# Independent fp32r, bf16 and zero-operand matmuls beside the final normalisation, with two new operand tiles in the FFN pool

A Trainium2 kernel in Tile, reviewed for correctness before it was run.

## The reference

~~~python
import math
import jax, jax.numpy as jnp
from jax import lax
import numpy as np
D_MODEL = 2048
BATCH = 1
SEQ = 256
DEPTH = 1
HEAD_DIM = 128
N_HEADS_A = 8
N_HEADS_B = 8
MIX_WIDTH = (N_HEADS_A + N_HEADS_B) * HEAD_DIM
KV_RANK = 256
IDX_HEADS = 16
IDX_DIM = 64
TOPK_MAX = 256
N_BUCKETS = 32
MAX_DISTANCE = 128
D_FF = 5632
CONV_WIDTH = 3
Q_BLOCK = 128
EPS = 1e-6
COL_SIZES = (
    N_HEADS_A * HEAD_DIM,
    KV_RANK,
    IDX_HEADS * IDX_DIM,
    IDX_DIM,
    IDX_HEADS,
    N_HEADS_B * HEAD_DIM,
    N_HEADS_B * HEAD_DIM,
    N_HEADS_B * HEAD_DIM,
    N_HEADS_B,
)
D_IN = sum(COL_SIZES)
kernel_name = 'hymba_dsa_fox_convffn_layer'
def rmsnorm(x, g):
    xf = x.astype(jnp.float32)
    y = xf * lax.rsqrt(jnp.mean(xf * xf, axis=-1, keepdims=True) + EPS)
    return (y * g.astype(jnp.float32)).astype(x.dtype)
def t5_bucket(n):
    max_exact = N_BUCKETS // 2
    nf = jnp.maximum(n, 1).astype(jnp.float32)
    large = max_exact + (jnp.log(nf / max_exact) / math.log(MAX_DISTANCE / max_exact)
                         * (N_BUCKETS - max_exact)).astype(jnp.int32)
    large = jnp.minimum(large, N_BUCKETS - 1)
    return jnp.where(n < max_exact, n, large)
def to_blocks(a):
    b, l = a.shape[0], a.shape[1]
    a = a.reshape((b, l // Q_BLOCK, Q_BLOCK) + a.shape[2:])
    return jnp.moveaxis(a, 1, 0)
def from_blocks(a):
    a = jnp.moveaxis(a, 0, 1)
    return a.reshape((a.shape[0], a.shape[1] * a.shape[2]) + a.shape[3:])
def dsa_mixer(q, c_kv, q_idx, k_idx, w_idx, w_uk, w_uv, t5_table):
    L = q.shape[1]
    nb = L // Q_BLOCK
    topk = min(TOPK_MAX, L // 4)
    key_pos = jnp.arange(L)
    q_lat = jnp.einsum('bthd,hdr->bthr', q, w_uk)
    def block(args):
        blk, ql, qi, wi = args
        t_pos = blk * Q_BLOCK + jnp.arange(Q_BLOCK)
        causal = key_pos[None, :] <= t_pos[:, None]
        dots = jnp.einsum('bthd,bsd->bths', qi, k_idx).astype(jnp.float32) * (IDX_DIM ** -0.5)
        score = jnp.einsum('bth,bths->bts', wi.astype(jnp.float32) * (IDX_HEADS ** -0.5),
                           jax.nn.relu(dots))
        score = jnp.where(causal[None], score, -jnp.inf)
        _, sel = lax.top_k(score, topk)
        c_sel = jax.vmap(lambda c, i: c[i])(c_kv, sel)
        dist = t_pos[None, :, None] - sel
        valid = dist >= 0
        bias = t5_table[t5_bucket(jnp.maximum(dist, 0))]
        logits = (jnp.einsum('bthr,btkr->bthk', ql, c_sel).astype(jnp.float32) * (HEAD_DIM ** -0.5)
                  + jnp.moveaxis(bias, -1, 2).astype(jnp.float32))
        logits = jnp.where(valid[:, :, None, :], logits, -jnp.inf)
        p = jax.nn.softmax(logits, axis=-1).astype(c_sel.dtype)
        return jnp.einsum('bthk,btkr->bthr', p, c_sel)
    o_lat = from_blocks(lax.map(block, (jnp.arange(nb), to_blocks(q_lat),
                                        to_blocks(q_idx), to_blocks(w_idx))))
    return jnp.einsum('bthr,hrd->bthd', o_lat, w_uv)
def fox_mixer(q, k, v, log_f):
    L = q.shape[1]
    nb = L // Q_BLOCK
    key_pos = jnp.arange(L)
    cum = jnp.cumsum(log_f.astype(jnp.float32), axis=1)
    cum_k = jnp.moveaxis(cum, 1, 2)
    def block(args):
        blk, qb, cq = args
        t_pos = blk * Q_BLOCK + jnp.arange(Q_BLOCK)
        causal = key_pos[None, :] <= t_pos[:, None]
        decay = jnp.moveaxis(cq, 1, 2)[..., None] - cum_k[:, :, None, :]
        logits = jnp.einsum('bthd,bshd->bhts', qb, k).astype(jnp.float32) * (HEAD_DIM ** -0.5) + decay
        logits = jnp.where(causal[None, None], logits, -jnp.inf)
        p = jax.nn.softmax(logits, axis=-1).astype(v.dtype)
        return jnp.einsum('bhts,bshd->bthd', p, v)
    return from_blocks(lax.map(block, (jnp.arange(nb), to_blocks(q), to_blocks(cum))))
def conv_ffn(h, w_up, conv_w, conv_b, w_down):
    L = h.shape[1]
    u = h @ w_up
    up = jnp.pad(u, ((0, 0), (CONV_WIDTH - 1, 0), (0, 0)))
    acc = conv_b
    for j in range(CONV_WIDTH):
        acc = acc + conv_w[j] * up[:, j:j + L]
    gate, val = jnp.split(acc, 2, axis=-1)
    return (jax.nn.silu(gate) * val) @ w_down
def setup_inputs(seed: int = 0) -> dict:
    key = jax.random.key(seed)
    ks = jax.random.split(key, 15)
    f32 = jnp.float32
    n = lambda k, s: jax.random.normal(k, s, f32)
    return {
        'x': n(ks[0], (BATCH, SEQ, D_MODEL)),
        'w_in': n(ks[1], (DEPTH, D_MODEL, D_IN)) * D_MODEL ** -0.5,
        'kv_norm_g': 1.0 + 0.02 * n(ks[2], (DEPTH, KV_RANK)),
        'w_uk': n(ks[3], (DEPTH, N_HEADS_A, HEAD_DIM, KV_RANK)) * KV_RANK ** -0.5,
        'w_uv': n(ks[4], (DEPTH, N_HEADS_A, KV_RANK, HEAD_DIM)) * KV_RANK ** -0.5,
        't5_table': 0.5 * n(ks[5], (N_BUCKETS, N_HEADS_A)),
        'fgate_b': 3.0 + 0.1 * n(ks[6], (DEPTH, N_HEADS_B)),
        'w_o': n(ks[7], (DEPTH, MIX_WIDTH, D_MODEL)) * MIX_WIDTH ** -0.5,
        'norm1_g': 1.0 + 0.02 * n(ks[8], (DEPTH, D_MODEL)),
        'norm2_g': 1.0 + 0.02 * n(ks[9], (DEPTH, D_MODEL)),
        'w_up': n(ks[10], (DEPTH, D_MODEL, 2 * D_FF)) * D_MODEL ** -0.5,
        'conv_w': 0.5 * n(ks[11], (DEPTH, CONV_WIDTH, 2 * D_FF)),
        'conv_b': 0.02 * n(ks[12], (DEPTH, 2 * D_FF)),
        'w_down': n(ks[13], (DEPTH, D_FF, D_MODEL)) * D_FF ** -0.5,
        'final_g': 1.0 + 0.02 * n(ks[14], (D_MODEL,)),
    }
def reference(x, w_in, kv_norm_g, w_uk, w_uv, t5_table, fgate_b, w_o, norm1_g, norm2_g,
              w_up, conv_w, conv_b, w_down, final_g):
    B, L, _ = x.shape
    split_points = [int(s) for s in np.cumsum(COL_SIZES)[:-1]]
    for l in range(DEPTH):
        h = rmsnorm(x, norm1_g[l])
        proj = h @ w_in[l]
        aq, akv, aiq, aik, aiw, bq, bk, bv, bf = jnp.split(proj, split_points, axis=-1)
        c_kv = rmsnorm(akv, kv_norm_g[l])
        o_a = dsa_mixer(aq.reshape(B, L, N_HEADS_A, HEAD_DIM), c_kv,
                        aiq.reshape(B, L, IDX_HEADS, IDX_DIM), aik, aiw,
                        w_uk[l], w_uv[l], t5_table)
        log_f = jax.nn.log_sigmoid(bf.astype(jnp.float32) + fgate_b[l].astype(jnp.float32))
        o_b = fox_mixer(bq.reshape(B, L, N_HEADS_B, HEAD_DIM),
                        bk.reshape(B, L, N_HEADS_B, HEAD_DIM),
                        bv.reshape(B, L, N_HEADS_B, HEAD_DIM), log_f)
        mix = jnp.concatenate([o_a.reshape(B, L, -1), o_b.reshape(B, L, -1)], axis=-1)
        x = x + mix @ w_o[l]
        x = x + conv_ffn(rmsnorm(x, norm2_g[l]), w_up[l], conv_w[l], conv_b[l], w_down[l])
    return rmsnorm(x, final_g)
_drawn_inputs = setup_inputs
def setup_inputs(seed=0):
    import zlib
    import numpy as np
    out = dict(_drawn_inputs(seed))
    spreads = {}
    factors = {'kv_norm_g': 8.0, 'fgate_b': 35.696, 'norm2_g': 4.828, 'conv_b': 4.455, 'final_g': 7.749}
    for name, (base, spread) in spreads.items():
        noise = np.random.default_rng([zlib.crc32(name.encode()), seed]).standard_normal(out[name].shape)
        drawn = base * np.exp(spread * noise) if base else spread * noise
        out[name] = __import__('jax').numpy.asarray(drawn.astype(out[name].dtype))
    for name, factor in factors.items():
        out[name] = (out[name] * factor).astype(out[name].dtype)
    return out
~~~

## The kernel before

This version passed the check below.

~~~python
import math
from contextlib import ExitStack
import numpy as np
import concourse.bass as bass
import concourse.tile as tile
from concourse import mybir
from concourse._compat import with_exitstack
from concourse.masks import make_identity
F32 = mybir.dt.float32
F32R = mybir.dt.float32r
AF = mybir.ActivationFunctionType
ALU = mybir.AluOpType
T = 256
DM = 2048
KT = DM // 128
FF = 5632
FT = FF // 128
EPS = 1e-6
BIG = 1e30
HEADS = 8
NB, MAXD = 32, 128
G1, G2, GF, KVG, FB, CW, CB = 0, 16, 32, 48, 50, 51, 51 + 264
NVEC = CB + 88
NG = CW
SQ, TK, KV, SLE = 3000, 2600, 1500, 0
WARM = 9
SL = 1400
RAW, WB, LOOK = 3, 4, 2
MANUAL = ("PE", "Activation", "DVE", "Pool")
@with_exitstack
def layer(ctx: ExitStack, tc: tile.TileContext, xT: bass.AP, vec: bass.AP, onehot: bass.AP,
          table: bass.AP, win: bass.AP, wkv: bass.AP, wo: bass.AP, wup: bass.AP, wdn: bass.AP,
          out: bass.AP):
    nc = tc.nc
    pe, act, dve, pool = nc.tensor, nc.scalar, nc.vector, nc.gpsimd
    PSUM = bass.MemoryType.PSUM
    const = ctx.enter_context(tc.tile_pool(name="const", bufs=1))
    wpool = ctx.enter_context(tc.tile_pool(name="weights", bufs=1))
    tmp = ctx.enter_context(tc.tile_pool(name="tmp", bufs=2))
    psa = ctx.enter_context(tc.tile_pool(name="psa", bufs=3, space=PSUM))
    psb = ctx.enter_context(tc.tile_pool(name="psb", bufs=5, space=PSUM))
    dram = ctx.enter_context(tc.tile_pool(name="dram", bufs=1, space=bass.MemoryType.DRAM))
    ctx.enter_context(tc.manual_schedule(engines={getattr(mybir.EngineType, e) for e in MANUAL}))
    def f32(ap):
        return ap.bitcast(F32)
    clock = [0.0]
    queue = []
    def step(job):
        try:
            job[0] += next(job[1])
        except StopIteration:
            queue.remove(job)
    def due():
        return min(queue, key=lambda j: j[0])
    def tick(ns):
        clock[0] += ns
        while queue and due()[0] <= clock[0]:
            step(due())
    def advance():
        clock[0] = max(clock[0], due()[0])
        step(due())
    def later(gen, lag=0):
        job = [clock[0] + lag, gen]
        queue.append(job)
        return job
    def finish(*jobs):
        while any(j in queue for j in jobs):
            advance()
    def wait(*jobs):
        while any(j in queue for j in jobs):
            yield 200
    vt = const.tile([128, NVEC], F32, name="vt")
    x_sb = const.tile([128, KT, T], F32, name="x_sb")
    xg = const.tile([128, KT, 2, T], F32R, name="xg")
    ident = const.tile([128, 128], F32, name="ident")
    ones = const.tile([128, 2], F32, name="ones")
    mhalf = const.tile([128, 2], F32, name="mhalf")
    dve.memset(ones, 1.0)
    act.activation(mhalf, ones, AF.Copy, scale=-0.5)
    def split(h, l, src, scale=None, n=T):
        if scale is None:
            act.activation(h, src, AF.Copy)
            yield 250 + n * 0.85
            dve.tensor_sub(l, src, f32(h))
        else:
            act.activation(h, src, AF.Copy, scale=scale)
            yield 250 + n * 0.85
            dve.scalar_tensor_tensor(l, src, scale, f32(h), op0=ALU.mult, op1=ALU.subtract)
        yield 200 + n * 1.1
    class Stream:
        def __init__(self):
            self.loads, self.pieces, self.loaded, self.taken = [], [], 0, 0
            self.ready = {}
        def add(self, src, n, before=None, cuts=None):
            for o in range(0, n, 1024):
                self.pieces.append((len(self.loads), o, min(1024, n - o), before))
            self.loads.append((src, n, cuts))
        def load(self, upto):
            while self.loaded <= min(upto, len(self.loads) - 1):
                src, n, cuts = self.loads[self.loaded]
                raw = wpool.tile([128, 2048], F32, name="raw", bufs=RAW)
                self.loads[self.loaded] = raw
                cuts = cuts or [(0, n, None)]
                for o, e, other in cuts:
                    if other:
                        other()
                    nc.sync.dma_start(raw[:, o:e], src[:, o:e])
                self.loaded += 1
        def prepare(self, i):
            e, o, n, before = self.pieces[i]
            if o == 0:
                self.load(e + RAW - 1)
            wh = wpool.tile([128, 1024], F32R, name="wh", bufs=WB)
            wl = wpool.tile([128, 1024], F32R, name="wl", bufs=WB)
            raw = self.loads[e]
            xs = before(o // 1024) if before else []
            m = 512 if i < 2 else n
            for c in range(0, n, m):
                for k in xs[c // 512:(c + m) // 512]:
                    act.activation(xg[:, k, 0], x_sb[:, k], AF.Copy, scale=vt[:, G1 + k:G1 + k + 1])
                act.activation(wh[:, c:c + m], raw[:, o + c:o + c + m], AF.Copy)
            yield 300 + n * 0.85
            for c in range(0, n, m):
                for k in xs[c // 512:(c + m) // 512]:
                    dve.scalar_tensor_tensor(xg[:, k, 1], x_sb[:, k], vt[:, G1 + k:G1 + k + 1], f32(xg)[:, k, 0],
                                             op0=ALU.mult, op1=ALU.subtract)
                dve.tensor_sub(wl[:, c:c + m], raw[:, o + c:o + c + m], f32(wh)[:, c:c + m])
            self.ready[i] = (wh, wl)
        def take(self):
            i = self.taken
            self.taken += 1
            for n in range(LOOK + 1) if i == 0 else [LOOK]:
                if i + n < len(self.pieces):
                    later(self.prepare(i + n), 0 if i else 1200 * n)
            while i not in self.ready:
                advance()
            return self.ready.pop(i)
    ws = Stream()
    def mac(acc, wh, wl, r, first, last):
        pe.matmul(acc, wh, r, start=first, stop=False, skip_group_check=True)
        pe.matmul(acc[:, 0], wl, r[:, 0], start=False, stop=last, skip_group_check=True)
    def evict(acc, out=None):
        t = tmp.tile([128, T], F32, name="ev_t")
        act.activation(t, acc[:, 1], AF.Copy)
        yield 550
        u = tmp.tile([128, T], F32, name="ev_u", bufs=3) if out is None else out
        dve.tensor_add(u, acc[:, 0], t)
        yield 500
        return u
    def proj(n, rhs):
        acc = psa.tile([128, 2, T], F32, name="acc")
        for k in range(n):
            if k % 8 == 0:
                wh, wl = ws.take()
            c = slice(k % 8 * 128, k % 8 * 128 + 128)
            mac(acc, wh[:, c], wl[:, c], rhs(k), k == 0, k == n - 1)
            tick(325)
        return acc
    def xrhs(k):
        return xg[:, k]
    def square_sums(parts, sqsum, first, last):
        for tt in range(2):
            pe.matmul(parts[tt], sqsum[:, tt * 128:tt * 128 + 128], ones[:, 0:1], start=first, stop=last,
                      skip_group_check=True)
    def sum_banks():
        return [psb.tile([128, 512], F32, name="att")[:, 0:1] for _ in range(2)]
    def token_scale(sqsums, width):
        yield SL
        parts = sum_banks()
        for n, q in enumerate(sqsums):
            square_sums(parts, q, n == 0, n == len(sqsums) - 1)
        yield 700
        r = yield from inverse_root(parts, width)
        return r
    def inverse_root(parts, width):
        v = tmp.tile([128, 2], F32, name="ts_v")
        for tt in range(2):
            dve.tensor_scalar(v[:, tt:tt + 1], parts[tt], 1.0 / width, EPS, op0=ALU.mult, op1=ALU.add)
        yield 200
        r = tmp.tile([128, 2], F32, name="ts_r")
        e = tmp.tile([128, 2], F32, name="ts_e")
        pool.tensor_tensor(r, v, mhalf, op=ALU.pow)
        yield 850
        r2 = tmp.tile([128, 2], F32, name="ts_r2")
        dve.tensor_mul(e, r, r)
        dve.scalar_tensor_tensor(e, v, -0.5, e, op0=ALU.mult, op1=ALU.mult)
        dve.scalar_tensor_tensor(r2, e, 1.5, r, op0=ALU.add, op1=ALU.mult)
        yield 800
        return r2
    def along_free(r):
        yield SL
        ps = psb.tile([128, 512], F32, name="att")
        for tt in range(2):
            pe.matmul(ps[:, tt * 128:tt * 128 + 128], r[:, tt:tt + 1].to_broadcast([128, 128]), ident,
                      start=True, stop=True)
        yield 900
        return ps[:, :T]
    with ExitStack() as mctx:
        mixp = mctx.enter_context(tc.tile_pool(name="mixp", bufs=1))
        mix = mixp.tile([128, 16, 2, T], F32R, name="mix")
        with ExitStack() as actx:
            ap1 = actx.enter_context(tc.tile_pool(name="ap1", bufs=1))
            ap2 = actx.enter_context(tc.tile_pool(name="ap2", bufs=2))
            sq = ap1.tile([128, T], F32, name="sqsum", tag="tm")
            rs1 = ap1.tile([128, 2], F32, name="rs1")
            rb = ap1.tile([128, T], F32, name="rb")
            rbq = ap1.tile([128, T], F32, name="rbq")
            def squares(c):
                s4 = ap1.tile([128, 4, T], F32, name="s4", tag="e0")
                act.activation(s4, x_sb[:, 4 * c:4 * c + 4], AF.Square)
                yield 1200
                p4 = sq if c == 0 else tmp.tile([128, T], F32, name="p4", bufs=1)
                dve.tensor_reduce(p4, s4.rearrange("p k t -> p t k"), axis=mybir.AxisListType.X, op=ALU.add)
                yield 1300
                if c:
                    pool.tensor_add(sq, sq, p4)
                    yield 900
            def norm1():
                yield from wait(*sqjobs)
                r = yield from token_scale([sq], DM)
                dve.tensor_copy(rs1, r)
                ps = yield from along_free(r)
                act.activation(rb, ps, AF.Copy)
                act.activation(rbq, ps, AF.Copy, scale=128.0 ** -0.5)
                yield 900
            sqjobs = []
            def split_x(c):
                def before(n):
                    if n == 1:
                        sqjobs.append(later(squares(c), SQ))
                    return [4 * c + 2 * n, 4 * c + 2 * n + 1]
                return before
            def load_x(a, b):
                def go():
                    if a == 0:
                        nc.sync.dma_start(vt[:, :NG], vec[:, :NG])
                    nc.sync.dma_start(x_sb[:, a:b], xT[:, a:b])
                return go
            ws.add(win[0], 2048, split_x(0), [(0, 512, load_x(0, 1)), (512, 1024, load_x(1, 2)), (1024, 1536, load_x(2, 4)),
                                         (1536, 2048, None)])
            for c in range(1, 4):
                ws.add(win[c], 2048, split_x(c), [(0, 1024, load_x(4 * c, 4 * c + 2)),
                                                     (1024, 2048, load_x(4 * c + 2, 4 * c + 4))])
            for n in range(4, 35):
                if n == 33:
                    ws.add(wkv[0], 1024)
                ws.add(win[n], 2048)
            for pr in range(4):
                ws.add(win[35 + 2 * pr], 2048)
                if pr < 3:
                    ws.add(wkv[pr + 1], 1024)
                ws.add(win[36 + 2 * pr], 2048)
            for n in range(16):
                ws.add(wo[n], 2048)
            for n in range(88):
                ws.add(wup[n], 2048)
            for n in range(16):
                for c in (0, 2048, 4096):
                    m = min(2048, FF - c)
                    ws.add(wdn[n][:, c:c + m], m)
            ws.load(1)
            nc.sync.dma_start(vt[:, NG:], vec[:, NG:])
            make_identity(nc, ident)
            accs = [psa.tile([128, 2, T], F32, name="acc") for _ in range(3)]
            accs.append(psb.tile([128, 2, T], F32, name="att"))
            s = ap1.tile([128, T], F32, name="s")
            kx = ap1.tile([128, 2, 2, T], F32R, name="kx")
            sm = ap1.tile([128, T], F32, name="sm")
            tm = ap1.tile([128, 2, 128], F32, name="tm", tag="tm")
            tn = ap1.tile([128, 2, 8], F32, name="tn")
            nhl = ap1.tile([128, 2, T], F32R, name="nhl")
            dve.memset(f32(nhl), 0.0)
            identr = ap1.tile([128, 192], F32R, name="identr")
            pool.memset(f32(identr), 0.0)
            act.activation(identr[:, 64:192], ident, AF.Copy)
            warm = psb.tile([128, 512], F32, name="att")
            for _ in range(WARM):
                pe.matmul(warm, nhl[:, 0, :128], nhl.rearrange("p a t -> p (a t)"), start=True, stop=True)
            pool.memset(f32(kx), 0.0)
            pool.memset(sm, 0.0)
            def per_token():
                yield SL
                ps = psb.tile([128, 512], F32, name="att")
                for tt in range(2):
                    pe.transpose(ps[:, tt * 128:tt * 128 + 128], sm[:, tt * 128:tt * 128 + 128], ident)
                yield 700
                return ps[:, :256].rearrange("p (a c) -> p a c", a=2)
            def index_keys(acc):
                yield from evict(acc, s)
                yield from wait(n1)
                dve.tensor_mul(s, s, rb)
                yield 500
                dve.scalar_tensor_tensor(sm[64:80], s[64:80], 1.0 / 32.0, rb[64:80], op0=ALU.mult, op1=ALU.mult)
                yield from split(kx[0:64, 0, 0], kx[0:64, 1, 0], s[0:64])
                ps = yield from per_token()
                act.activation(tm, ps, AF.Copy)
                ps = psb.tile([128, 512], F32, name="att")
                pe.matmul(ps, identr[:, 0:128], kx[:, :, 0], start=True, stop=True)
                yield 700
                act.activation(kx[64:128, :, 1], ps[64:128].rearrange("p (a t) -> p a t", a=2), AF.Copy)
                yield 700
            def gates():
                yield from wait(mj)
                G = slice(96, 104)
                gw = ap1.tile([128, 5, T], F32, name="gw", tag="e0")
                z, ab, y, y2, pl = (gw[G, n] for n in range(5))
                e = ab
                P1, P2 = 1000, 900
                pool.tensor_scalar(z, s[G], vt[G, FB:FB + 1], None, op0=ALU.add)
                yield P1
                pool.tensor_scalar(y, z, -1.0, None, op0=ALU.mult)
                yield P1
                dve.tensor_tensor(ab, z, y, op=ALU.min)
                yield P2
                act.activation(e, ab, AF.Exp)
                yield 600
                pool.tensor_scalar(y2, e, 2.0, None, op0=ALU.add)
                yield P1
                dve.reciprocal(y, y2)
                yield 2500
                pool.tensor_mul(y, y, e)
                yield P2
                pool.tensor_mul(y2, y, y)
                yield P2
                pool.tensor_scalar(pl, y2, 2.0 / 17, 2.0 / 15, op0=ALU.mult, op1=ALU.add)
                yield P1
                for n in (13, 11, 9, 7, 5, 3, 1):
                    pool.tensor_mul(pl, pl, y2)
                    yield P2
                    pool.tensor_scalar(pl, pl, 2.0 / n, None, op0=ALU.add)
                    yield P1
                pool.tensor_mul(pl, pl, y)
                yield P2
                pool.tensor_scalar(z, z, -1.0, 0.0, op0=ALU.mult, op1=ALU.max)
                yield P1
                pool.tensor_add(pl, pl, z)
                pool.memset(ab, 1.0)
                yield P1
                dve.tensor_tensor_scan(sm[G], ab, pl, 0.0, ALU.mult, ALU.add)
                yield 900
                yield from split(nhl[:, 0], nhl[:, 1], sm)
                ps = yield from per_token()
                act.activation(tn, ps[:, :, 96:104], AF.Copy)
                yield 600
            av = ap1.tile([128, 4, T], F32, name="av", tag="e1")
            csq = [av[:, 2 + rt] for rt in range(2)]
            cT = ap1.tile([128, 2, 2, T], F32R, name="cT")
            def latent_half(rt, acc):
                yield from evict(acc, av[:, rt])
                yield from wait(n1)
                dve.tensor_mul(av[:, rt], av[:, rt], rb)
                yield 500
                act.activation(csq[rt], av[:, rt], AF.Square)
                yield 550
            def latent():
                yield from wait(*lj)
                r = yield from token_scale(csq, 256)
                rc = yield from along_free(r)
                for rt in range(2):
                    dve.scalar_tensor_tensor(av[:, rt], av[:, rt], vt[:, KVG + rt:KVG + rt + 1], rc,
                                             op0=ALU.mult, op1=ALU.mult)
                    yield 500
                for rt in range(2):
                    yield from split(cT[:, rt, 0], cT[:, rt, 1], av[:, rt])
            tdd = dram.tile([128, HEADS * 384], F32, name="tdd")
            td1 = dram.tile([HEADS, 384], F32, name="td1")
            def t5():
                oh = ap2.tile([NB, 384], F32, name="oh", tag="p")
                nc.sync.dma_start(oh, onehot)
                tb = ap2.tile([NB, HEADS], F32, name="tb", tag="st")
                nc.sync.dma_start(tb, table)
                yield 10000
                ps = psb.tile([128, 512], F32, name="att")
                pe.matmul(ps[:HEADS, :384], tb, oh, start=True, stop=True)
                yield 1000
                td = ap2.tile([HEADS, 384], F32, name="td", tag="p")
                act.activation(td, ps[:HEADS, :384], AF.Copy)
                yield 1000
                nc.sync.dma_start(td1, td)
                nc.sync.dma_start(tdd, bass.AP(tensor=td1.tensor, offset=td1.offset,
                                               ap=[[0, 128], [1, HEADS * 384]]))
            sc = ap1.tile([128, 384], F32, name="sc")
            def causal(t, fill):
                v = t[:, 128:384].rearrange("p (b j) -> p b j", b=2)
                pool.affine_select(v, v, pattern=[[0, 2], [-1, 128]], compare_op=ALU.is_ge, fill=fill,
                                   base=0, channel_multiplier=1)
            def query(acc, scale, box):
                u = None if scale is None else ap2.tile([128, T], F32, name="qf", bufs=3)
                u = yield from evict(acc, u)
                if scale is not None:
                    pool.tensor_mul(u, u, scale)
                    yield 850
                q = ap2.tile([128, 2, T], F32R, name="qk", bufs=4)
                yield from split(q[:, 0], q[:, 1], u)
                box += [q, u]
            def index_scores(i, acc):
                box = []
                yield from query(acc, None, box)
                qi = box[0]
                yield from wait(mj)
                if i:
                    yield from wait(ij[i - 1])
                yield SL
                for tt in (1, 0):
                    nk = 128 + 128 * tt
                    d = psb.tile([128, 512], F32, name="att")
                    dv = d[:, :2 * nk].rearrange("p (a k) -> p a k", a=2)
                    ts = slice(tt * 128, tt * 128 + 128)
                    pe.matmul(dv, qi[:, 0, ts], kx[:, 0, :, :nk], start=True, stop=False)
                    pe.matmul(dv, qi[:, 0, ts], kx[:, 1, :, :nk], start=False, stop=False)
                    pe.matmul(dv, qi[:, 1, ts], kx[:, 0, :, :nk], start=False, stop=True)
                    yield 300 + 2.7 * nk
                    rl = ap2.tile([128, 512], F32, name="rl", tag="kk", bufs=4)
                    act.activation(rl[:, :2 * nk], d[:, :2 * nk], AF.Relu)
                    yield 350 + 1.7 * nk
                    o = sc[:, 0:256] if tt else sc[:, 256:384]
                    for a in range(2):
                        w = tm[:, tt, 64 + 2 * i + a:65 + 2 * i + a]
                        r = rl[:, a * nk:a * nk + nk]
                        if i == 0 and a == 0:
                            dve.tensor_scalar(o, r, w, None, op0=ALU.mult)
                        else:
                            dve.scalar_tensor_tensor(o, r, w, o, op0=ALU.mult, op1=ALU.add)
            wk = ap1.tile([128, 384], F32, name="wk")
            m8 = ap1.tile([128, 16], F32, name="m8")
            mb = wk
            def topk():
                yield from wait(*ij)
                yield 800
                causal(sc, -3e38)
                yield 1000
                for r in range(8):
                    for tt in (1, 0):
                        c = slice(0, 256) if tt else slice(256, 384)
                        src = wk if r else sc
                        dve.max(m8[:, tt * 8:tt * 8 + 8], src[:, c])
                        dve.match_replace(wk[:, c], m8[:, tt * 8:tt * 8 + 8], src[:, c], -3e38)
                        yield TK
                dve.tensor_tensor(mb, wk, sc, op=ALU.is_equal)
                dve.tensor_scalar(mb, mb, -BIG, None, op0=ALU.mult)
            def head(q, k, comb, v, col, slot, slack):
                (q, qf), (k, kf), (v, vf) = q, k, v
                yield slack
                lg = psb.tile([128, 512], F32, name="att")
                pe.matmul(lg[:, 0:128], qf[:, 0:128], kf[:, 0:128], start=True, stop=True)
                o = lg[:, T:2 * T]
                pe.matmul(o, q[:, 0, 128:], k[:, 0], start=True, stop=False)
                pe.matmul(o, q[:, 0, 128:], k[:, 1], start=False, stop=False)
                pe.matmul(o, q[:, 1, 128:], k[:, 0], start=False, stop=True)
                yield 900
                p = ap2.tile([128, 384], F32, name="p")
                st = ap2.tile([128, 8], F32, name="st")
                parts = ((0, 256, 256, 0), (1, 0, 128, 256))
                for i, o, n, w in parts:
                    dve.tensor_tensor_reduce(out=p[:, w:w + n], in0=lg[:, o:o + n], in1=comb[:, w:w + n],
                                             op0=ALU.add, op1=ALU.min, scale=-1.0, scalar=3e38,
                                             accum_out=st[:, i:i + 1])
                yield 500
                for i, o, n, w in parts:
                    act.activation(p[:, w:w + n], p[:, w:w + n], AF.Exp, bias=st[:, i:i + 1], scale=-1.0,
                                   accum_out=st[:, 2 + i:3 + i])
                yield 1150
                dve.reciprocal(st[:, 4:6], st[:, 2:4])
                dve.tensor_scalar(p[:, 0:256], p[:, 0:256], st[:, 4:5], None, op0=ALU.mult)
                dve.tensor_scalar(p[:, 256:384], p[:, 256:384], st[:, 5:6], None, op0=ALU.mult)
                yield 900 + slack
                tp = psb.tile([128, 512], F32, name="att")
                for dst, s_ in ((0, 256), (128, 0), (256, 128)):
                    pe.transpose(tp[:, dst:dst + 128], p[:, s_:s_ + 128], ident)
                yield 950
                pt = ap1.tile([128, 2, 256], F32R, name="pt", tag=f"e{slot % 2}")
                ptf = ap2.tile([128, 128], F32, name="ptf")
                act.activation(pt[:, 0], tp[:, :256], AF.Copy)
                act.activation(ptf, tp[:, 256:384], AF.Copy)
                yield 500
                dve.tensor_sub(pt[:, 1], tp[:, :256], f32(pt)[:, 0])
                yield 500 + slack
                o = psb.tile([128, 512], F32, name="att")
                c = slice(col, col + 128)
                for n, (a, b) in enumerate(((0, 0), (0, 1), (1, 0))):
                    pe.matmul(o[:, :T], v[:, a, c], pt[:, b], start=(n == 0), stop=False, skip_group_check=True)
                pe.matmul(o[:, 128:T], vf[:, c], ptf, start=False, stop=True, skip_group_check=True)
                yield 900
                yield from split(mix[:, slot, 0], mix[:, slot, 1], o[:, :T])
            def keys_values(wh, wl, box):
                wh, wl = (w.rearrange("p (a m c) -> p a m c", a=2, m=2) for w in (wh, wl))
                os_ = []
                for hh in range(2):
                    c = slice(hh * 128, hh * 128 + 128)
                    o = psb.tile([128, 512], F32, name="att")
                    n = 0
                    for rt in range(2):
                        for w, b in ((wh, 0), (wh, 1), (wl, 0)):
                            pe.matmul(o[:, :T], w[:, 0, rt, c], cT[:, rt, b], start=(n == 0), stop=(n == 5))
                            n += 1
                    yield 900
                    t = ap2.tile([128, 2, T], F32R, name="kk", tag="kk", bufs=4)
                    tf = ap2.tile([128, 128], F32, name="kf", bufs=4)
                    box.append((t, tf))
                    yield from split(t[:, 0], t[:, 1], o[:, :T])
                    act.activation(tf, o[:, :128], AF.Copy)
                o = psb.tile([128, 512], F32, name="att")
                for tt in range(2):
                    ts = slice(tt * 128, tt * 128 + 128)
                    n = 0
                    for rt in range(2):
                        for w, b in ((wh, 0), (wh, 1), (wl, 0)):
                            pe.matmul(o[:, tt * T:tt * T + T], cT[:, rt, b, ts], w[:, 1, rt, :],
                                      start=(n == 0), stop=(n == 5))
                            n += 1
                yield 1600
                v = ap2.tile([128, 2, 256], F32R, name="v")
                vf = ap2.tile([128, 256], F32, name="vf")
                box.append((v, vf))
                act.activation(vf, o[:, T:], AF.Copy)
                yield from split(v[:, 0], v[:, 1], o[:, :T])
            later(t5(), 6000)
            for c in range(4):
                if c < 3:
                    for n in range(2):
                        wh, wl = ws.take()
                        for j in range(2):
                            for f in range(4):
                                w = slice((4 * j + f) * 128, (4 * j + f) * 128 + 128)
                                k = 4 * c + 2 * n + j
                                mac(accs[f], wh[:, w], wl[:, w], xg[:, k], k == 0, False)
                                tick(325)
                else:
                    p = [ws.take(), ws.take()]
                    n1 = later(norm1())
                    for f, js in ((0, (0, 1)), (1, (0, 1)), (0, (2, 3)), (1, (2, 3)), (2, range(4)), (3, range(4))):
                        for j in js:
                            wh, wl = p[j // 2]
                            w = slice((j % 2 * 4 + f) * 128, (j % 2 * 4 + f) * 128 + 128)
                            mac(accs[f], wh[:, w], wl[:, w], xg[:, 12 + j], False, j == 3)
                            tick(325)
                        if 3 not in js:
                            continue
                        if f == 0:
                            mj = later(index_keys(accs[0]))
                            later(gates(), 1000)
                        elif f == 3:
                            ij = [later(index_scores(0, accs[3]))]
                        else:
                            lj = (lj if f == 2 else []) + [later(latent_half(f - 1, accs[f]))]
            lat = later(latent(), 1000)
            for i in range(1, 8):
                ij.append(later(index_scores(i, proj(KT, xrhs))))
            tk = later(topk())
            def values(accs, v):
                act.activation(v[1], accs[1][:, 0], AF.Copy, scale=rs1[:, 1:2])
                yield from split(v[0][:, 0], v[0][:, 1], accs[0][:, 0], rs1[:, 0:1])
            def decay(cb, h):
                nk = psb.tile([128, 512], F32, name="att")
                sel = identr[:, 160 + h:161 + h].to_broadcast([128, 128])
                pe.matmul(nk[:, :T], sel, nhl[:, 0], start=True, stop=False)
                pe.matmul(nk[:, :T], sel, nhl[:, 1], start=False, stop=True)
                yield 500
                for tt, w, n in ((1, 0, 256), (0, 256, 128)):
                    dve.tensor_scalar(cb[:, w:w + n], nk[:, :n], tn[:, tt, h:h + 1], None, op0=ALU.subtract)
                yield 800
                causal(cb, -BIG)
            def head_b(acc, qbox, qjob, cb, djob, v, vjob, col, slot):
                box = []
                yield from query(acc, rb, box)
                yield from wait(qjob, djob, vjob)
                yield from head(qbox, box, cb, v, col, slot, SL)
            for pr in range(4):
                accs = [psa.tile([128, 2, T], F32, name="acc") for _ in range(2)]
                for k in range(KT):
                    if k % 4 == 0:
                        wh, wl = ws.take()
                    c = slice(k % 4 * 256, k % 4 * 256 + 256)
                    for tt in range(2):
                        ts = slice(tt * 128, tt * 128 + 128)
                        a = accs[tt][:, 0]
                        pe.matmul(a, xg[:, k, 0, ts], wh[:, c], start=(k == 0), stop=False)
                        pe.matmul(a, xg[:, k, 0, ts], wl[:, c], start=False, stop=False)
                        pe.matmul(a, xg[:, k, 1, ts], wh[:, c], start=False, stop=(k == KT - 1))
                        tick(327)
                v = (ap2.tile([128, 2, 256], F32R, name="v"), ap2.tile([128, 256], F32, name="vf"))
                vjob = later(values(accs, v))
                for hh in range(2):
                    h = 2 * pr + hh
                    cb = ap2.tile([128, 384], F32, name="comb")
                    djob = later(decay(cb, h), 1000)
                    if h == 7:
                        finish(lat)
                        kv = []
                        kvjob = later(keys_values(*ws.take(), kv), KV)
                    acc = proj(KT, xrhs)
                    qbox = []
                    qjob = later(query(acc, rbq, qbox))
                    acc = proj(KT, xrhs)
                    later(head_b(acc, qbox, qjob, cb, djob, v, vjob, hh * 128, h))
            def bias(cb, h):
                for w, n, j in ((0, 256, 0), (256, 128, 128)):
                    nc.sync.dma_start(cb[:, w:w + n], bass.AP(
                        tensor=tdd.tensor, offset=tdd.offset + h * 384 + 127 + j, ap=[[HEADS * 384 - 1, 128], [1, n]]))
                yield 4000
                pool.tensor_add(cb, cb, mb)
            def head_a(acc, cb, bjob, kv, kvjob, hh, slot):
                box = []
                yield from query(acc, rbq, box)
                yield from wait(bjob, kvjob)
                yield from head(box, kv[hh], cb, kv[2], hh * 128, slot, SL if slot < 14 else SLE)
            finish(tk)
            jobs = []
            for pr in range(4):
                for hh in range(2):
                    h = 2 * pr + hh
                    cb = ap2.tile([128, 384], F32, name="comb")
                    bjob = later(bias(cb, h))
                    acc = proj(KT, xrhs)
                    jobs.append(later(head_a(acc, cb, bjob, kv, kvjob, hh, 8 + h)))
                    if hh == 0 and pr < 3:
                        kv2 = []
                        kvjob2 = later(keys_values(*ws.take(), kv2), 2500)
                kv, kvjob = kv2, kvjob2
            wo_accs = [psa.tile([128, 2, T], F32, name="acc") for _ in range(2)]
            last = []
            for o in range(2):
                for k in range(14):
                    if k % 8 == 0:
                        wh, wl = ws.take()
                    c = slice(k % 8 * 128, k % 8 * 128 + 128)
                    if k > 7:
                        finish(jobs[k - 8])
                    mac(wo_accs[o], wh[:, c], wl[:, c], mix[:, k], k == 0, False)
                    tick(325)
                last.append((wh, wl))
            for k in (14, 15):
                finish(jobs[k - 8])
                for o, (wh, wl) in enumerate(last):
                    c = slice((k - 8) * 128, (k - 7) * 128)
                    mac(wo_accs[o], wh[:, c], wl[:, c], mix[:, k], False, k == 15)
                    tick(325)
        ssq = const.tile([128, T], F32, name="ssq")
        def residual(o, acc, up):
            u = yield from evict(acc)
            x = x_sb[:, o]
            dve.tensor_add(x, x, u)
            yield 500
            if up:
                yield from split(xg[:, o, 0], xg[:, o, 1], x, vt[:, G2 + o:G2 + o + 1])
            q = tmp.tile([128, T], F32, name="p4", bufs=1)
            act.activation(ssq if o == 0 else q, x, AF.Square)
            yield 550
            if o:
                pool.tensor_add(ssq, ssq, q)
                yield 850
            if not up:
                dve.tensor_scalar(x, x, vt[:, GF + o:GF + o + 1], None, op0=ALU.mult)
        xj = [later(residual(o, wo_accs[o], True), 200 * o) for o in range(2)]
        for o in range(2, 16):
            xj.append(later(residual(o, proj(KT, lambda k: mix[:, k]), True)))
    with ExitStack() as fctx:
        fp = fctx.enter_context(tc.tile_pool(name="fp", bufs=1))
        fw = fctx.enter_context(tc.tile_pool(name="fw", bufs=2))
        rb2 = fp.tile([128, T], F32, name="rb2")
        def norm2():
            yield from wait(*xj)
            r = yield from token_scale([ssq], DM)
            ps = yield from along_free(r)
            act.activation(rb2, ps, AF.Copy)
            yield 550
        n2 = later(norm2())
        g = fp.tile([128, FT, 2, T], F32R, name="g")
        us = [fp.tile([128, T + 2], F32, name=f"us{n}") for n in range(2)]
        for u in us:
            pool.memset(u[:, 0:2], 0.0)
        def conv(f, acc, gate):
            s_ = yield from evict(acc)
            yield from wait(n2)
            u = us[f % 2]
            pool.tensor_mul(u[:, 2:], s_, rb2)
            yield 850
            c = fw.tile([128, T], F32, name=f"conv{f % 2}", bufs=2 - f % 2)
            act.activation(c, u[:, 2:], AF.Identity, scale=vt[:, CW + 3 * f + 2:CW + 3 * f + 3],
                           bias=vt[:, CB + f:CB + f + 1])
            yield 550
            for j in (1, 0):
                dve.scalar_tensor_tensor(c, u[:, j:j + T], vt[:, CW + 3 * f + j:CW + 3 * f + j + 1], c,
                                         op0=ALU.mult, op1=ALU.add)
            yield 900
            if gate is None:
                act.activation(c, c, AF.Silu)
                yield 550
                boxes[f].append(c)
            else:
                gj, gbox = gate
                yield from wait(gj)
                pool.tensor_mul(c, gbox[0], c)
                yield 850
                yield from split(g[:, f // 2, 0], g[:, f // 2, 1], c)
        boxes = {}
        gj = []
        def hrhs(k):
            finish(xj[k])
            return xg[:, k]
        for i in range(FT):
            boxes[2 * i] = []
            gate = later(conv(2 * i, proj(KT, hrhs), None))
            gj.append(later(conv(2 * i + 1, proj(KT, hrhs), (gate, boxes[2 * i]))))
        def grhs(k):
            finish(gj[k])
            return g[:, k]
        oj = []
        for o in range(15):
            oj.append(later(residual(o, proj(FT, grhs), False)))
        acc = psa.tile([128, 2, T], F32, name="acc")[:, 0]
        for k in range(FT):
            if k % 8 == 0:
                wh, wl = ws.take()
            w = slice(k % 8 * 128, k % 8 * 128 + 128)
            pe.matmul(acc, wh[:, w], g[:, k, 0], start=(k == 0), stop=False)
            pe.matmul(acc, wh[:, w], g[:, k, 1], start=False, stop=False)
            pe.matmul(acc, wl[:, w], g[:, k, 0], start=False, stop=(k == FT - 1))
            tick(327)
            if k == FT - 8:
                finish(*oj)
                parts = sum_banks()
                square_sums(parts, ssq, True, False)
        x = x_sb[:, 15]
        dve.tensor_add(x, acc, x)
        q = tmp.tile([128, T], F32, name="p4", bufs=1)
        dve.tensor_mul(q, x, x)
        square_sums(parts, q, False, True)
        box = []
        def norm3():
            r = yield from inverse_root(parts, DM)
            ps = yield from along_free(r)
            box.append(ps)
        n3 = later(norm3())
        dve.tensor_scalar(x, x, vt[:, GF + 15:GF + 16], None, op0=ALU.mult)
        finish(n3)
        rb3 = box[0]
        for a, b in ((0, 1), (1, 2), (2, 4), (4, 8), (8, 12), (12, 16)):
            dve.tensor_tensor(x_sb[:, a:b], rb3[:, None, :].to_broadcast([128, b - a, T]), x_sb[:, a:b], op=ALU.mult)
            nc.sync.dma_start(out[:, a:b], x_sb[:, a:b])
def _bucket(n):
    n = np.asarray(n)
    ex = NB // 2
    nf = np.maximum(n, 1).astype(np.float32)
    large = ex + (np.log(nf / np.float32(ex)) / np.float32(math.log(MAXD / ex))
                  * np.float32(NB - ex)).astype(np.int32)
    return np.where(n < ex, n, np.minimum(large, NB - 1))
def _layout(i):
    f = lambda n: np.asarray(i[n])
    asc = np.ascontiguousarray
    def tiles(w, n):
        k, c = w.shape
        return asc(w.reshape(k // 128, 128, c // n, n).transpose(2, 1, 0, 3).reshape(c // n, 128, k // 128 * n))
    def cols(v):
        return v.reshape(-1, 128).T
    w = f("w_in")[0]
    cut = np.cumsum([1024, 256, 1024, 64, 16, 1024, 1024, 1024])
    aq, akv, aiq, aik, aiw, bq, bk, bv, bf = np.split(w, cut, axis=1)
    misc = np.zeros((DM, 128), np.float32)
    misc[:, 0:64], misc[:, 64:80], misc[:, 96:104] = aik, aiw, bf
    bqt, bkt = tiles(bq, 128), tiles(bk, 128)
    bvt = tiles(bv, 256).reshape(4, 128, 2, 2048).transpose(0, 2, 1, 3)
    aiqt = tiles(aiq, 128)
    first = np.concatenate([tiles(misc, 128), tiles(akv, 128), aiqt[:1]])
    first = first.reshape(4, 128, 4, 4, 128).transpose(2, 1, 3, 0, 4).reshape(4, 128, 2048)
    parts = [first, aiqt[1:]]
    for p in range(4):
        parts += [bvt[p], bqt[2 * p:2 * p + 1], bkt[2 * p:2 * p + 1], bqt[2 * p + 1:2 * p + 2], bkt[2 * p + 1:2 * p + 2]]
    parts.append(tiles(aq, 128))
    win = asc(np.concatenate(parts))
    uk = f("w_uk")[0].reshape(4, 2, 128, 2, 128).transpose(0, 4, 3, 1, 2)
    uv = f("w_uv")[0].reshape(4, 2, 2, 128, 128).transpose(0, 3, 2, 1, 4)
    wkv = asc(np.stack([uk, uv], axis=2).reshape(4, 128, 1024))
    wo = f("w_o")[0]
    wo = tiles(np.concatenate([wo[1024:], wo[:1024]]), 128)
    def pairs(a):
        s = a.shape[:-1]
        return np.swapaxes(a.reshape(s + (2, FT, 128)), -3, -2).reshape(s + (2 * FF,))
    wup = tiles(pairs(f("w_up")[0]), 128)
    wdn = tiles(f("w_down")[0], 128)
    vec = np.zeros((128, NVEC), np.float32)
    vec[:, G1:G1 + 16], vec[:, G2:G2 + 16], vec[:, GF:GF + 16] = (
        cols(f("norm1_g")[0]), cols(f("norm2_g")[0]), cols(f("final_g")))
    vec[:, KVG:KVG + 2] = cols(f("kv_norm_g")[0])
    vec[96:104, FB] = f("fgate_b")[0]
    vec[:, CW:CW + 264] = pairs(f("conv_w")[0]).reshape(3, 88, 128).transpose(2, 1, 0).reshape(128, 264)
    vec[:, CB:CB + 88] = cols(pairs(f("conv_b")[0]))
    dist = np.maximum(255 - np.arange(384), 0)
    onehot = (np.arange(NB)[:, None] == _bucket(dist)[None]).astype(np.float32)
    xT = asc(f("x")[0].T.reshape(KT, 128, T).transpose(1, 0, 2))
    return {"xT": xT, "vec": vec, "onehot": onehot, "table": asc(f("t5_table")), "win": win, "wkv": wkv,
            "wo": wo, "wup": wup, "wdn": wdn}
def kernel(**inputs):
    import concourse.bacc as _bacc
    import concourse.tile as _tile
    from concourse.bass_utils import run_bass_kernel_spmd as _run
    arrays = _layout(inputs)
    nc = _bacc.Bacc("TRN2", target_bir_lowering=False, num_devices=1)
    args = [nc.dram_tensor(n, a.shape, mybir.dt.from_np(a.dtype), kind="ExternalInput").ap()
            for n, a in arrays.items()]
    args.append(nc.dram_tensor("out", (128, KT, T), F32, kind="ExternalOutput").ap())
    with _tile.TileContext(nc) as tc:
        layer(tc, *args)
    r = _run(nc, [arrays], core_ids=[0])
    got = r.results[0]["out"]
    return np.ascontiguousarray(got.transpose(2, 1, 0).reshape(1, T, DM))
~~~

## The change

After the last down-projection, four groups of six matmuls go to a separate PSUM tile while the last normalisation and stores run. They cover fp32r weights against `g`, bf16 against bf16, fp32r weights against a zero tile, and fp32r weights against `xg`. A bf16 copy of part of `g` (`gb`) and a zero tile (`zz`) supply the extra operands. Nothing reads the PSUM result, so the layer's outputs stay as they were.

~~~diff
--- before.py
+++ after.py
@@ -707,8 +707,12 @@
             return g[:, k]
         oj = []
         for o in range(15):
             oj.append(later(residual(o, proj(FT, grhs), False)))
+        gb = fp.tile([128, 640], mybir.dt.bfloat16, name="gb")
+        act.activation(gb, f32(g)[:, 0:2].rearrange("p k a t -> p (k a t)")[:, 0:640], AF.Copy)
+        zz = fp.tile([128, 256], F32R, name="zz")
+        dve.memset(f32(zz), 0.0)
         acc = psa.tile([128, 2, T], F32, name="acc")[:, 0]
         for k in range(FT):
             if k % 8 == 0:
                 wh, wl = ws.take()
@@ -734,8 +738,17 @@
         n3 = later(norm3())
         dve.tensor_scalar(x, x, vt[:, GF + 15:GF + 16], None, op0=ALU.mult)
         finish(n3)
         rb3 = box[0]
+        spare = psb.tile([128, 512], F32, name="att")
+        for j in range(6):
+            pe.matmul(spare, wh[:, j * 128:j * 128 + 128], g[:, j], start=True, stop=True)
+        for j in range(6):
+            pe.matmul(spare, gb[:, 0:128], gb[:, 128:640], start=True, stop=True)
+        for j in range(6):
+            pe.matmul(spare[:, :256], wh[:, j * 128:j * 128 + 128], zz, start=True, stop=True)
+        for j in range(6):
+            pe.matmul(spare, wh[:, j * 128:j * 128 + 128], xg[:, j], start=True, stop=True)
         for a, b in ((0, 1), (1, 2), (2, 4), (4, 8), (8, 12), (12, 16)):
             dve.tensor_tensor(x_sb[:, a:b], rb3[:, None, :].to_broadcast([128, b - a, T]), x_sb[:, a:b], op=ALU.mult)
             nc.sync.dma_start(out[:, a:b], x_sb[:, a:b])
 def _bucket(n):
~~~

## The check

The check is the build for the chip, then a run in the instruction-level simulator with its race detector on. The run must end, and the outputs must be finite and agree with the reference within bounds. The ways it can end:

A. it passes
B. a data race: two accesses to the same memory (SBUF, PSUM or DRAM) that nothing orders, a PSUM bank conflict among them
C. a semaphore race: a wait that different increments can meet, or an increment or clear that is not ordered with a wait and can change what the wait sees
D. deadlock or hang: instructions wait on each other for ever, whether the build finds the cycle, the simulator stops, or the run times out
E. NaN or inf turns up in an output or on the way
F. wrong values: finite, but they differ from the reference by more than the check allows
G. a read of memory that was never written or still holds another tile's data, or an access out of bounds
H. the build refuses the kernel: no space, an operand or instruction that the hardware rules do not allow, or a check of the builder such as low-precision accumulation
I. the chip stops the program with an error

## The review, before the run

**SBUF space, the largest risk.** `gb` and `zz` are new tags in `fp`, which is open together with `const`, `weights`, `tmp` and `fw`. The sums below are bytes per partition, each slot rounded up to 32.
- `const`: `vt` 1632, `x_sb` 16384, `xg` 32768, `ident` 512, `ones` and `mhalf` 64, `ssq` 1024. Sum 52384.
- `weights`: `raw` 3×8192, `wh` 4×4096, `wl` 4×4096. Sum 57344.
- `tmp`: `ev_t` 2048, `ev_u` 3072, the four `ts_*` tags 256, `p4` 1024. Sum 6400.
- `fp` before: `rb2` 1024, `g` 44·2·256·4 = 90112, `us0` and `us1` 2112. Sum 93248.
- `fw`: `conv0` twice and `conv1` once. Sum 3072.

The old total is 212448. The Trainium skill's SBUF page gives 224 KiB active less 16 KiB of descriptor scratch, about 208 KiB or 212992 bytes. That leaves 544 bytes.

`gb` needs 640·2 = 1280 and `zz` needs 256·4 = 1024. The new total is 214752, which is 1760 bytes over. No pool that is still open can give bytes back: `mixp`, `ap1` and `ap2` have already closed.

The attention phase is a cross-check on the limit. It holds the same 116128 of `const`, `weights` and `tmp`, plus `mix` 32768, `ap1` about 28576 and `ap2` about 34880. That is about 212352, again just under 212992. Two phases packed to the same ceiling, and `bufs=2 - f % 2` leaving `conv1` a single buffer, suggest the limit really lies there.

**Unwritten weight columns, the second risk.** The new loops read `wh[:, j * 128:j * 128 + 128]` for `j in range(6)`, which is columns 0 to 767. `wh` is the last piece taken, at k = 40. The last load has `m = min(2048, FF - c)` = 1536, cut into pieces of 1024 and 512.

`prepare` therefore writes only columns 0 to 511 of that 1024-column tile. For j = 4 and 5 the read covers columns 512 to 767. Those bytes still belong to the tile that used the slot four pieces earlier. The simulator would refuse the first group at j = 4, if the build gets that far.

**PSUM.** `psa` has 3 banks and `psb` 5, which is all 8. When `spare` is written, `parts` holds at most two `att` slots and `rb3` one, so a slot is free. Every spare matmul has `start=True, stop=True`, and the full [128, 512] tile is one bank. `rb3` stays in its own slot. `spare` is never read, so its values cannot reach `out`.

**Ordering.** `grhs` has run `finish(gj[k])` for every k before `gb` is traced. Tile orders the ACT write of `gb` and the DVE write of `zz` before the PE reads. The PE queue keeps the spare matmuls after the final transposing matmuls of `along_free`. `xg` has no late writer, because `residual(..., False)` skips its split. No manual semaphore is added.

**Shapes and dtypes.** `f32(g)[:, 0:2]` flattens to 1024 contiguous columns, and 640 are taken. Both operands of the `gb` matmul are bf16 and the output is fp32 PSUM. A 2-D output with a [128, 2, 256] moving operand already occurs in `index_keys`: `pe.matmul(ps, identr[:, 0:128], kx[:, :, 0], ...)`. `zz` is cleared through an fp32 view exactly as `nhl` is. Each moving operand has at most 512 columns.

**Numerics.** The path to `out` is unchanged.

**Least trust:** the two allocations in `fp`. Space is settled at build time, before the stale read of `wh` can be executed.

A 4%, B 1%, C 1%, D 1%, E 1%, F 1%, G 25%, H 65%, I 1%

Forecast: H

## The result

The version was refused by the build.

~~~text
ValueError: Not enough space for pool "fw" with 3 kb per partition, max_allocated=0 in MemoryType.SB. There was 1.125 kb per partition left
  Pool allocated at kernel.py:659
  line 816, in kernel: layer(tc, *args)
~~~

## The repair

A later version passed the same check. Against the failing version:

~~~diff
--- before.py
+++ after.py
@@ -675,7 +675,7 @@
             u = us[f % 2]
             pool.tensor_mul(u[:, 2:], s_, rb2)
             yield 850
-            c = fw.tile([128, T], F32, name=f"conv{f % 2}", bufs=2 - f % 2)
+            c = fw.tile([128, T], F32, name=f"conv{f % 2}", tag=f"conv{f % 2}", bufs=2 - f % 2)
             act.activation(c, u[:, 2:], AF.Identity, scale=vt[:, CW + 3 * f + 2:CW + 3 * f + 3],
                            bias=vt[:, CB + f:CB + f + 1])
             yield 550
@@ -708,9 +708,9 @@
         oj = []
         for o in range(15):
             oj.append(later(residual(o, proj(FT, grhs), False)))
-        gb = fp.tile([128, 640], mybir.dt.bfloat16, name="gb")
-        act.activation(gb, f32(g)[:, 0:2].rearrange("p k a t -> p (k a t)")[:, 0:640], AF.Copy)
-        zz = fp.tile([128, 256], F32R, name="zz")
+        gb = fw.tile([128, 512], mybir.dt.bfloat16, name="gb", tag="conv0", bufs=2)
+        act.activation(gb, f32(g)[:, 0:2].rearrange("p k a t -> p (k a t)")[:, 0:512], AF.Copy)
+        zz = fw.tile([128, 256], F32R, name="zz", tag="conv1", bufs=1)
         dve.memset(f32(zz), 0.0)
         acc = psa.tile([128, 2, T], F32, name="acc")[:, 0]
         for k in range(FT):
@@ -741,13 +741,13 @@
         rb3 = box[0]
         spare = psb.tile([128, 512], F32, name="att")
         for j in range(6):
-            pe.matmul(spare, wh[:, j * 128:j * 128 + 128], g[:, j], start=True, stop=True)
+            pe.matmul(spare, wh[:, j % 4 * 128:j % 4 * 128 + 128], g[:, j], start=True, stop=True)
         for j in range(6):
-            pe.matmul(spare, gb[:, 0:128], gb[:, 128:640], start=True, stop=True)
+            pe.matmul(spare, gb[:, 0:128], gb, start=True, stop=True)
         for j in range(6):
-            pe.matmul(spare[:, :256], wh[:, j * 128:j * 128 + 128], zz, start=True, stop=True)
+            pe.matmul(spare[:, :256], wh[:, j % 4 * 128:j % 4 * 128 + 128], zz, start=True, stop=True)
         for j in range(6):
-            pe.matmul(spare, wh[:, j * 128:j * 128 + 128], xg[:, j], start=True, stop=True)
+            pe.matmul(spare, wh[:, j % 4 * 128:j % 4 * 128 + 128], xg[:, j], start=True, stop=True)
         for a, b in ((0, 1), (1, 2), (2, 4), (4, 8), (8, 12), (12, 16)):
             dve.tensor_tensor(x_sb[:, a:b], rb3[:, None, :].to_broadcast([128, b - a, T]), x_sb[:, a:b], op=ALU.mult)
             nc.sync.dma_start(out[:, a:b], x_sb[:, a:b])
~~~

## Which parts matter

Each of these was run through the same check:

- only the part of the repair at lines 678 to 678 (from `c = fw.tile([128, T], F32, name=f"conv{f % 2}", bufs=2 - f % 2)`) of the failing version: was refused by the build, as before
- only the part of the repair at lines 711 to 713 (from `gb = fp.tile([128, 640], mybir.dt.bfloat16, name="gb")`) of the failing version: was refused by the build ("IndexError: slice (Some(128), Some(640), None) for dimension 1 is out of range [0, 512] for [128, 512] /   line 816, in kernel: layer(tc, *args) /   line 746, in layer: pe.matmul(spare, gb[:, 0:128], gb[:, 128:640], start=True, stop=True)")
- only the part of the repair at lines 744 to 750 (from `pe.matmul(spare, wh[:, j * 128:j * 128 + 128], g[:, j], start=True, st`) of the failing version: was refused by the build ("AssertionError: matmul output free dimension mismatch: expected 640 (rhs free dimension), but got 512 /   line 816, in kernel: layer(tc, *args) /   line 746, in layer: pe.matmul(spare, gb[:, 0:128], gb, start=True, stop=True)")
- the repair without its part at lines 678 to 678 (from `c = fw.tile([128, T], F32, name=f"conv{f % 2}", bufs=2 - f % 2)`) of the failing version: passed the check
- the repair without its part at lines 711 to 713 (from `gb = fp.tile([128, 640], mybir.dt.bfloat16, name="gb")`) of the failing version: was refused by the build ("AssertionError: matmul output free dimension mismatch: expected 640 (rhs free dimension), but got 512 /   line 816, in kernel: layer(tc, *args) /   line 746, in layer: pe.matmul(spare, gb[:, 0:128], gb, start=True, stop=True)")
- the repair without its part at lines 744 to 750 (from `pe.matmul(spare, wh[:, j * 128:j * 128 + 128], g[:, j], start=True, st`) of the failing version: was refused by the build ("IndexError: slice (Some(128), Some(640), None) for dimension 1 is out of range [0, 512] for [128, 512] /   line 816, in kernel: layer(tc, *args) /   line 746, in layer: pe.matmul(spare, gb[:, 0:128], gb[:, 128:640], start=True, stop=True)")

## Why

**Fault.** Two new tiles are allocated in `fp`, which had room for only 384 bytes more:

`gb = fp.tile([128, 640], mybir.dt.bfloat16, name="gb")`
`zz = fp.tile([128, 256], F32R, name="zz")`

Each is the only tile of its name in a `bufs=1` pool, so each adds its full width per partition. `gb` adds 640·2 = 1280 bytes and `zz` adds 256·4 = 1024 bytes, 2304 in all.

**How the message comes about.** The pool `fw` opens after `const`, `weights`, `tmp` and `fp`, and all four stay open with it. It needs two `conv0` slots and one `conv1` slot of 1024 bytes, the 3 kb in the message. The tool found 1.125 kb left, which is 1152 bytes, so the build is 1920 bytes short.

Without `gb` and `zz`, 1152 + 2304 = 3456 bytes would have been left. `fw` takes 3072 of them, so the earlier version had 384 bytes to spare. The message names `fw` because it is placed last; its own lines did not change.

The refusal does not come at the `tile()` lines. In the run with only lines 744 to 750 repaired, `fp` was still too large, yet the free-dimension mismatch at line 746 came first. The space check therefore follows the tracing of that line.

**What removes it.** Lines 711 to 713 move both tiles into `fw`, under tags whose slots already exist. `gb` shrinks to 512 bf16 columns, exactly the 1024 bytes of a `conv0` slot. `zz` fills the 1024-byte `conv1` slot. `fp` returns to its old size and `fw` stays at 3 kb, so this is a cure.

By the arithmetic (not run), each part of that edit is needed:
- Moving only one tile frees 1280 or 1024 bytes, less than 1920.
- A 640-column `gb` under the tag `conv0` would raise both `conv0` slots to 1280 bytes and `fw` to 3584, which is 128 over the 3456 available.

Line 746 must follow the narrower `gb`. With lines 711 to 713 alone, `gb[:, 128:640]` is out of range. With lines 744 to 750 alone, a 640-column `gb` does not fit the 512-column output. The two parts pass only together.

Line 678, the added `tag=`, has nothing to do with the fault: the repair passed without it. That pass also implies that the given `name` already served as the tag. Otherwise the new `conv0` and `conv1` tags would have added 3072 bytes where 384 were free.

**A second suspect, not settled.** The same block changes `j` to `j % 4` in the `wh` slices. The last piece of `wdn` is 512 columns wide (1536 = 1024 + 512), so the final `wh` holds written columns 0 to 511. For j = 4 and 5 the failing version reads columns 512 to 767, which still belong to the tile that held the slot before. The simulator should refuse that read. No run keeps `j` with the other edits in place, so whether `j % 4` was needed is not run.

The smallest repair that the runs support is lines 711 to 713 with lines 744 to 750.

## On a chip

The fault does not reach a chip, because the build stops when it cannot place `fw`. The limit is not the checker's invention: the Trainium skill's page "SBUF — State Buffer" gives about 208 KiB usable per partition on trn2 after the descriptor scratch. What the 1920 bytes that did not fit would overwrite, if they were placed anyway, nothing shown tells.

## The review in hindsight

The forecast was right, and the step that decided it was adding up every open pool. The review listed `const`, `weights`, `tmp`, `fp` and `fw`, found 544 bytes free before the change, and set 2304 new bytes against them. It also saw that `mixp`, `ap1` and `ap2` had closed and could give nothing back.

The sum is slightly off. It gives 1312 bytes left for `fw`, where the tool reports 1152, so 160 bytes go unaccounted for and the shortage is 1920, not 1760. With a smaller addition such a gap could have turned the answer: the real slack before the change was 384 bytes, not 544.

The review rightly put the refusal ahead of the `wh` read, since the build must finish before the simulator runs. Its claim about columns 512 to 767 agrees with the repair's `j % 4`, but no run tests it.

## What to carry to other kernels

When a change adds a tile to a pool, sum, in bytes per partition, all pools that are open together at any time while that pool is open, and compare the largest sum with the usable SBUF, not with the size of the tile. A pool opened later may be the one refused, although its own lines did not change. A tag whose earlier tiles are done can hold a new tile at no cost in space if the new tile is no larger than the slot and the tag's number of buffers stays the same; a larger one raises every buffer of that tag.
